# A change to a kernel

A Trainium2 kernel in raw Bass. Each change is traced through the code before it is run; then its result is given, and at the end why.

## The inputs

From the reference program:

~~~python
D_MODEL = 1024
BATCH = 1
SEQ = 512
DEPTH = 1
N_META = 16
M_HEADS = 4
M_HEAD_DIM = D_MODEL // 8
M_WIDTH = M_HEADS * M_HEAD_DIM
M_CHUNK = 64
CONV_WIDTH = 4
A_HEADS = 8
A_HEAD_DIM = D_MODEL // 16
A_WIDTH = A_HEADS * A_HEAD_DIM
KV_RANK = D_MODEL // 8
IDX_HEADS = 4
IDX_DIM = 64
IDX_SCALE = (IDX_HEADS * IDX_DIM) ** -0.5
TOPK_MAX = 256
Q_BLOCK = 128
REL_BUCKETS = 32
REL_MAX_EXACT = 16
REL_MAX_DIST = 128
N_EXPERTS = 16
N_GROUPS = 4
TOPK_EXPERTS = 2
D_EXPERT = D_MODEL // 2
DN_ALPHA = (2 * DEPTH) ** 0.25
DN_BETA = (8 * DEPTH) ** -0.25
IN_SPLITS = (M_WIDTH, M_WIDTH, M_WIDTH, M_WIDTH, M_HEADS, M_HEADS,
             A_WIDTH, KV_RANK, IDX_HEADS * IDX_DIM, IDX_DIM, IDX_HEADS,
             D_MODEL, D_MODEL)
N_IN = sum(IN_SPLITS)
kernel_name = 'hybrid_mlstm_dsa_moe_deepnorm'
_drawn_inputs = setup_inputs
def setup_inputs(seed: int = 0) -> dict:
    key = jax.random.key(seed)
    ks = jax.random.split(key, 26)
    nrm = lambda k, shape, s: jax.random.normal(k, shape, jnp.float32) * s
    gain = lambda k, shape: 1.0 + nrm(k, shape, 0.02)
    L, D, E = DEPTH, D_MODEL, N_EXPERTS
    b_if = jnp.concatenate([nrm(ks[5], (L, M_HEADS), 0.1),
                            jnp.linspace(3.0, 6.0, M_HEADS)[None] + nrm(ks[6], (L, M_HEADS), 0.1)], axis=-1)
    return {
        'x': nrm(ks[0], (BATCH, SEQ, D), 1.0),
        'meta_tokens': nrm(ks[1], (N_META, D), 1.0),
        'ln_in_g': gain(ks[2], (D,)),
        'ln_in_b': nrm(ks[3], (D,), 0.02),
        'w_in': nrm(ks[4], (L, D, N_IN), D ** -0.5),
        'conv_w': nrm(ks[7], (L, CONV_WIDTH, 2 * M_WIDTH), CONV_WIDTH ** -0.5),
        'b_if': b_if,
        'mnorm_g': gain(ks[8], (L, M_WIDTH)),
        'kv_norm_g': gain(ks[9], (L, KV_RANK)),
        'w_uk': nrm(ks[10], (L, A_HEADS, KV_RANK, A_HEAD_DIM), KV_RANK ** -0.5),
        'w_uv': nrm(ks[11], (L, A_HEADS, KV_RANK, A_HEAD_DIM), KV_RANK ** -0.5),
        'w_branch_m': nrm(ks[12], (L, M_WIDTH, D), M_WIDTH ** -0.5),
        'w_branch_a': nrm(ks[13], (L, A_WIDTH, D), A_WIDTH ** -0.5),
        'w_out': nrm(ks[14], (L, D, D), D ** -0.5 * DN_BETA),
        'ln1_g': gain(ks[15], (L, D)),
        'ln1_b': nrm(ks[16], (L, D), 0.02),
        'w_router': nrm(ks[17], (D, E), D ** -0.5),
        'b_router': nrm(ks[18], (E,), 0.01),
        'w_gate': nrm(ks[19], (L, E, D, D_EXPERT), D ** -0.5),
        'w_up': nrm(ks[20], (L, E, D, D_EXPERT), D ** -0.5),
        'w_down': nrm(ks[21], (L, E, D_EXPERT, D), D_EXPERT ** -0.5 * DN_BETA),
        'ln2_g': gain(ks[22], (L, D)),
        'ln2_b': nrm(ks[23], (L, D), 0.02),
        'rel_bias': nrm(ks[24], (REL_BUCKETS, A_HEADS), 0.2),
    }
def setup_inputs(seed=0):
    import zlib
    import numpy as np
    out = dict(_drawn_inputs(seed))
    spreads = {}
    factors = {'mnorm_g': 4.464, 'kv_norm_g': 4.53, 'ln2_g': 2.823, 'ln2_b': 2.909}
    for name, (base, spread) in spreads.items():
        noise = np.random.default_rng([zlib.crc32(name.encode()), seed]).standard_normal(out[name].shape)
        drawn = base * np.exp(spread * noise) if base else spread * noise
        out[name] = jnp.asarray(drawn.astype(out[name].dtype))
    for name, factor in factors.items():
        out[name] = (out[name] * factor).astype(out[name].dtype)
    return out
~~~

## The kernel

This version passes the check below. Parts that the changes do not touch are left out, as marked.

~~~python
import math
from contextlib import ExitStack
import numpy as np
import concourse.bass as bass
from concourse import mybir
F32 = mybir.dt.float32
F32R = mybir.dt.float32r
F16 = mybir.dt.float16
BF16 = mybir.dt.bfloat16
I32 = mybir.dt.int32
U32 = mybir.dt.uint32
ALU = mybir.AluOpType
ACT = mybir.ActivationFunctionType
AX = mybir.AxisListType
P = 128
D = 1024
KC = D // P
S = 512
TT = S // P
# ... lines 20 to 24 left out
AH, AD = 8, 64
# ... lines 26 to 28 left out
BUCKETS, MAX_EXACT, MAX_DIST = 32, 16, 128
NE, GROUPS, EG = 16, 4, 4
F = 512
# ... lines 32 to 44 left out
LISTS = TILES_E * NE
NO_TOKEN = 2 * S
STRIP = T
FX = STRIP + P - 1 + 1
def bucket_of(dist):
    n = np.maximum(dist, 0)
    nf = np.maximum(n, MAX_EXACT).astype(np.float32)
    large = MAX_EXACT + (np.log(nf / np.float32(MAX_EXACT)) / np.float32(math.log(MAX_DIST / MAX_EXACT))
                         * np.float32(BUCKETS - MAX_EXACT)).astype(np.int32)
    return np.where(n < MAX_EXACT, n, np.minimum(large, BUCKETS - 1))
class Chain:
    def __init__(self, eng, sem):
        self.eng, self.sem, self.n = eng, sem, 0
    def __call__(self, ins):
        self.n += 1
        ins.then_inc(self.sem, 1)
# ... lines 61 to 67 stand in the diff
        def at(name, shape, dtype, kb):
            return nc.alloc_sbuf_tensor_at(name, shape, dtype, offset=base + int(kb * 1024))
        def sem(name):
            return ctx.enter_context(nc.semaphore(name))
# ... lines 72 to 75 left out
        def little(name, shape, dtype=F32):
            nonlocal small_at
            n = int(np.prod(shape[1:])) * (2 if dtype in (BF16, F16) else 4)
# ... lines 79 to 121 left out
        rconst = little("rconst", [P, 2 * NE + GROUPS])
        entry = little("entry", [P, 2 * TT], I32)
        chosen = little("chosen", [P, TT, NE], BF16)
        weight = little("weight", [P, 2, TT])
        dest = little("dest", [P, 2 * TT], I32)
        source_row = little("source_row", [P, LISTS], I32)
        result_row = little("result_row", [P, LISTS], I32)
        now_source = little("now_source", [P, 2], I32)
        now_result = little("now_result", [P, 2], I32)
        most = little("most", [P, 1], I32)
        wr = little("wr", [P, KC, NE])
        A0 = 62.0
# ... lines 134 to 175 left out
        gates = [at(f"gate{i}", [P, S], F32, A0 + (69.5 + 2 * i if i < 12 else 108 + 2 * (i - 12))) for i in range(2 * KC)]
# ... lines 177 to 182 left out
        h1 = at("h1", [P, TT, D], F32, A0 + 120.5)
        yT_hi = at("yT_hi", [P, KC, S], F32R, A0)
        yT_lo = at("yT_lo", [P, KC, S], F32R, A0 + 16)
        h1T = at("h1T", [P, 2, D], F32, 48)
        g1 = at("g1", [P, D], F32, A0 + 136.5)
        b1 = at("b1", [P, D], F32, A0 + 140.5)
# ... lines 189 to 197 stand in the diff
        xg = [at(f"xg{i}", [P, D], F32, x) for i, x in enumerate((24, 48))]
        xe_hi = at("xe_hi", [P, KC, P], F32R, 28)
        xe_lo = at("xe_lo", [P, KC, P], F32R, 32)
        gate = at("gate", [P, F], F32, 36)
        hid = at("hid", [P, F], F32, 38)
        hd_hi = at("hd_hi", [P, F // P, P], F32R, 40)
        hd_lo = at("hd_lo", [P, F // P, P], F32R, 42)
        ye = [at(f"ye{i}", [P, D], F32, x) for i, x in enumerate((44, 52))]
        o_xe = at("o_xe", [P, KC, P], F32, 28)
        o_hd = at("o_hd", [P, F // P, P], F32, 40)
# ... lines 208 to 211 left out
        bank = [ctx.enter_context(nc.psum_tensor(f"bank{i}", [P, 512], F32)) for i in range(4)]
        wide = [ctx.enter_context(nc.psum_tensor(f"wide{i}", [P, 1024], F32)) for i in range(2)]
        bank += [wide[0][:, 0:512], wide[0][:, 512:1024], wide[1][:, 0:512], wide[1][:, 512:1024]]
        names = """
# ... lines 216 to 231 left out
            late_consts z_added var1_ready rstd1_ready h1n_ready h1t_done h1t_used h1t_out logit_ready h1_ready h1_stored
            logits_r_done scores_ready chosen_ready  dest_ready  listed lists_loaded lists_ready
            m_hi_ready m_lo_ready m_used xe_done xe_hi_ready xe_lo_ready gate_ready hid_ready hd_done
            hd_hi_ready hd_lo_ready y_out passed pool_move all_scattered alpha_ready
# ... lines 236 to 245 left out
        def proj(c0, n, to=0):
# ... lines 247 to 286 left out
        def expert_unit(e, part):
            if part < 4:
                w = a["w_gate" if part < 2 else "w_up"][0]
                half = w[bass.ds(e, 1), (part % 2) * (D // 2):(part % 2 + 1) * (D // 2), :]
                return half.rearrange("o (k p) n -> p (o k) n", p=P)
            half = a["w_down"][0][bass.ds(e, 1), :, (part % 2) * (D // 2):(part % 2 + 1) * (D // 2)]
# ... lines 293 to 295 left out
        def _(sp):
            sp.dma_start(relb[:, :], a["rel_bias"]).then_inc(q["table_in"], 16)
            sp.dma_start(oneh[:, :], onehot).then_inc(q["table_in"], 16)
# ... lines 299 to 316 left out
            sp.dma_start(gbc[:, :], bcast_rows(a["ln_in_g"], D)).then_inc(q["load_late"], 16)
            sp.dma_start(bbc[:, :], bcast_rows(a["ln_in_b"], D)).then_inc(q["load_late"], 16)
            sp.dma_start(kvg[:, :], bcast_rows(a["kv_norm_g"], R)).then_inc(q["load_late"], 16)
            load(2)
            load(3)
            for i in range(TT):
                sp.wait_ge(q["h_ready"], i + 1)
                sp.dma_start(h_dram[i * P:(i + 1) * P, :], xn[:, i, :]).then_inc(q["h_stored"], 16)
# ... lines 325 to 335 left out
            for h in range(AH):
                src = bass.AP(tensor=table_dram.tensor, offset=table_dram.offset + h * P * FX + P - 1,
# ... lines 338 to 340 left out
            for u in range(U_GATE + 2, NU):
                load(u)
                if u == U_BR + 2:
                    sp.wait_ge(q["heads_lo"], 2 * MH)
                    for i in range(TT):
                        sp.dma_start(h1[:, i, :], h_dram[i * P:(i + 1) * P, :]).then_inc(q["h_loaded"], 16)
            sp.dma_start(list_dram.rearrange("(p x) o -> p (x o)", p=P), no_token).then_inc(q["late_consts"], 16)
            sp.dma_start(ln1g[:, :], a["ln1_g"][0].rearrange("(c p) -> p c", p=P), allow_slow_non_contiguous=True).then_inc(q["late_consts"], 16)
# ... lines 349 to 354 stand in the diff
            sp.dma_start(b1[:, :], bcast_rows(a["ln1_b"][0], D)).then_inc(q["late_consts"], 16)
            def m_load(e, part, slot):
                sp.dma_start(m_raw[slot][:, :].rearrange("p (c n) -> p c n", c=4), expert_unit(e, part)).then_inc(m_loaded[slot], 16)
# ... lines 358 to 362 left out
            order += [(NE - 1, 4), (NE - 1, 5)]
            for u in range(MR):
# ... lines 365 to 371 stand in the diff
                for slot in range(MR):
                    e, part = order[MR + slot]
                    sp.wait_ge(q["m_lo_ready"], j * MR + (slot + 1 - MR))
                    m_load(j * 2 + (e - 2), part, slot)
            for slot in range(MR):
# ... lines 377 to 383 stand in the diff
                with sp.Fori(0, LISTS - NE) as w:
                    sp.wait_ge(q["o_free"], w + 1)
# ... lines 386 to 390 left out
            for i in range(TT):
                sp.dma_start(y1[:, i, :], y_dram[i * P:(i + 1) * P, :]).then_inc(x_loaded[i], 16)
                sp.dma_start(y2[:, i, :], y_dram[S + i * P:S + (i + 1) * P, :]).then_inc(x_loaded[i], 16)
            for i in range(TT):
                sp.wait_ge(q["out_ready"], i + 1)
                sp.dma_start(out[0, i * P:(i + 1) * P, :], h1[:, i, :]).then_inc(q["out_stored"], 16)
            sp.wait_ge(q["out_stored"], 16 * TT)
        @block.gpsimd
        def _(pool):
# ... lines 400 to 419 left out
            for h in range(MH):
                step(nc.gpsimd.tensor_copy(sel_row[64:68, h, :], ident[64:68, 64 + h:65 + h].to_broadcast([MH, P])))
# ... lines 422 to 434 left out
            for i in range(TT):
                pool.wait_ge(q["xn_ready"], i + 1)
                step(nc.gpsimd.tensor_tensor(xn[:, i, :], xn[:, i, :], gbc[:, :], ALU.mult))
                nc.gpsimd.tensor_tensor(xn[:, i, :], xn[:, i, :], bbc[:, :], ALU.add).then_inc(q["h_ready"], 1)
# ... lines 439 to 446 left out
            nc.gpsimd.memset(v_ext[:, :, :, P:P + 1], 1.0).then_inc(q["const_done"], 1)
            pool.wait_ge(q["const_done"], 3)
# ... lines 449 to 470 stand in the diff
                nc.gpsimd.tensor_copy(now_source[:, slot:slot + 1], source_row[:, bass.ds(e, 1)]).then_inc(q["pool_move"], 1)
                pool.wait_ge(q["pool_move"], done + 1)
                pool.sem_inc(q["passed"], 1)
                pool.indirect_dma_start(xg[slot][:, :], None, h1_dram[:, :], bass.IndirectOffsetOnAxis(ap=now_source[:, slot:slot + 1].bitcast(U32), axis=0)).then_inc(sem or gathered[slot], 16)
            def scatter(e, done, slot, sem=None):
                nc.gpsimd.tensor_copy(now_result[:, slot:slot + 1], result_row[:, bass.ds(e, 1)]).then_inc(q["pool_move"], 1)
                pool.wait_ge(q["pool_move"], done + 1)
                pool.sem_inc(q["passed"], 1)
                pool.indirect_dma_start(y_dram[:, :], bass.IndirectOffsetOnAxis(ap=now_result[:, slot:slot + 1].bitcast(U32), axis=0),
                                        ye[slot][:, :], None, bounds_check=2 * S - 1, oob_is_err=False).then_inc(sem or scattered[slot], 16)
            pool.wait_ge(q["z_part"], 4 * TT)
# ... lines 482 to 491 stand in the diff
            pool.wait_ge(q["xe_done"], 3)
            gather(4, 4, 0)
# ... lines 494 to 509 left out
                pool.wait_ge(scattered[(e - 1) % 2], 16 * ((e - 1) // 2 + 1))
                pool.sem_inc(q["ye_free"], 1)
# ... lines 512 to 517 stand in the diff
                    pool.wait_ge(q["o_act"], w * 4 + 4)
                    pool.sem_inc(q["passed"], 1)
                    scatter(w + NE, w * 2 + (2 * NE + 2), 0, q["o_scattered"])
# ... lines 521 to 530 left out
        def _(act):
# ... lines 532 to 537 left out
            def tables_out(h0):
                for h in (h0, h0 + 1):
# ... lines 540 to 542 left out
                    nc.scalar.activation(ftab[:, h % 2, :], wide[h % 2][:, 0:FX], ACT.Copy).then_inc(q["table_out"], 1)
                for h in (h0, h0 + 1):
                    act.wait_ge(q["table_out"], h + 1)
                    act.dma_start(table_dram[h], ftab[:, h % 2, :]).then_inc(table_stored[h % 2], 16)
# ... lines 547 to 733 left out
            def m_split_hi(n, j=0):
                slot = n % MR
                act.wait_ge(m_loaded[slot], j * 16 + 16 * (n // MR + 1))
                if n >= MS:
# ... lines 738 to 744 stand in the diff
                    act.wait_ge(q["h1t_used"], i - 1)
                nc.scalar.activation(h1T[:, i % 2, :], wide[i % 2][:, :], ACT.Copy).then_inc(q["h1t_out"], 1)
# ... lines 747 to 753 stand in the diff
            act.wait_ge(q["logit_ready"], 1)
            nc.scalar.activation(tmp_r[0][:, :, :], tmp_r[3][:, :, :], ACT.Sigmoid).then_inc(q["scores_ready"], 1)
            def xe_hi_out(e):
                act.wait_ge(q["xe_done"], e + 1)
                nc.scalar.activation(xe_hi[:, :, :], wide[1][:, :].rearrange("p (c x) -> p c x", c=KC), ACT.Copy).then_inc(q["xe_hi_ready"], 1)
            def silu_gate(e, used):
                act.wait_ge(q["m_used"], used)
                nc.scalar.activation(gate[:, :], bank[0][:, :], ACT.Silu).then_inc(q["gate_ready"], 1)
            def hd_hi_out(e):
                act.wait_ge(q["hd_done"], e + 1)
                nc.scalar.activation(hd_hi[:, :, :], bank[3][:, :].rearrange("p (c x) -> p c x", c=F // P), ACT.Copy).then_inc(q["hd_hi_ready"], 1)
            def result_out(slot, used, stored):
                act.wait_ge(q["m_used"], used)
# ... lines 767 to 774 stand in the diff
            m_split_hi(4)
            xe_hi_out(1)
            m_split_hi(5)
# ... lines 778 to 788 left out
            with act.Fori(0, NE // 2 - 1) as j:
                expert_act(j, 0)
                expert_act(j, 1)
# ... lines 792 to 798 stand in the diff
                with act.Fori(0, LISTS - NE) as w:
                    act.wait_ge(q["o_pe"], w * 4 + 1)
                    nc.scalar.activation(o_xe[:, :, :], wide[1][:, :].rearrange("p (c x) -> p c x", c=KC), ACT.Copy).then_inc(q["o_act"], 1)
                    act.wait_ge(q["o_pe"], w * 4 + 2)
                    nc.scalar.activation(gate[:, :], bank[0][:, :], ACT.Silu).then_inc(q["o_act"], 1)
                    act.wait_ge(q["o_pe"], w * 4 + 3)
                    nc.scalar.activation(o_hd[:, :, :], bank[3][:, :].rearrange("p (c x) -> p c x", c=F // P), ACT.Copy).then_inc(q["o_act"], 1)
                    act.wait_ge(q["o_pe"], w * 4 + 4)
                    nc.scalar.activation(ye[0][:, :], wide[0][:, :], ACT.Copy).then_inc(q["o_act"], 1)
            for i in range(TT):
                act.wait_ge(q["rstd2_ready"], i + 1)
                act.wait_ge(q["norm2_ready"], i + 1)
                nc.scalar.activation(h1[:, i, :], h1[:, i, :], ACT.Identity, bias=shift2[:, i:i + 1], scale=rstd1[:, i:i + 1]).then_inc(q["gain_ready"], 1)
        @block.tensor
        def _(pe):
# ... lines 814 to 838 left out
            def tables(h0):
                for h in (h0, h0 + 1):
                    if h >= 2:
                        pe.wait_ge(q["table_out"], h - 1)
                    rb = relb[:, h:h + 1].to_broadcast([BUCKETS, P])
                    nc.tensor.matmul(wide[h % 2][:, 0:512], rb, oneh[:, 0:512], start=True, stop=True)
                    nc.tensor.matmul(wide[h % 2][:, 512:FX], rb, oneh[:, 512:FX], start=True, stop=True).then_inc(q["table_done"], 1)
# ... lines 846 to 969 left out
            def logits(n):
                qb = n // 2
                nr = P * (qb + 1)
                for i in range(4):
# ... lines 974 to 977 left out
                    o = wide[m % 2]
# ... lines 979 to 1054 left out
            def router(i):
                pe.wait_ge(q["h1t_out"], i + 1)
# ... lines 1057 to 1059 left out
            for i in range(TT):
                pe.wait_ge(q["h1n_ready"], i + 1)
                if i == 0:
                    pe.wait_ge(q["z_added"], TT)
                if i >= 2:
                    pe.wait_ge(q["h1t_out"], i - 1)
                for c in range(KC):
                    mm = nc.tensor.transpose(wide[i % 2][:, c * P:(c + 1) * P], h1[:, i, c * P:(c + 1) * P], ident[:, :])
                mm.then_inc(q["h1t_done"], 1)
# ... lines 1069 to 1079 stand in the diff
            for j in range(TT):
                mm = nc.tensor.matmul(bank[1][:, TT * NE:(TT + 1) * NE], ones_b[:, :], chosen[:, j, :], start=(j == 0), stop=(j == TT - 1))
            mm.then_inc(q["logits_r_done"], 1)
            def m_unit(u, s, outp, part, x_hi, x_lo):
# ... lines 1084 to 1090 left out
                mm.then_inc(q["m_used"], 1)
            def tokens(slot, count):
                pe.wait_ge(gathered[slot], count)
                for c in range(KC):
                    mm = nc.tensor.transpose(wide[1][:, c * P:(c + 1) * P], xg[slot][:, c * P:(c + 1) * P], ident[:, :])
                mm.then_inc(q["xe_done"], 1)
            def hidden(e):
                pe.wait_ge(q["hid_ready"], e + 1)
# ... lines 1099 to 1109 stand in the diff
                e, n = j * 2 + (1 + s), MU * (1 + s)
                pe.wait_ge(q["xe_lo_ready"], j * 2 + (2 + s))
                m_unit(j * MR + (n - 1), 1, bank[0][:, :], 0, xe_hi, xe_lo)
                m_unit(j * MR + n, 2, bank[0][:, :], 1, xe_hi, xe_lo)
                m_unit(j * MR + (n + 1), 0, bank[1][:, :], 0, xe_hi, xe_lo)
                m_unit(j * MR + (n + 2), 1, bank[1][:, :], 1, xe_hi, xe_lo)
                tokens(s, j * 16 + 32)
                pe.wait_ge(q["hd_lo_ready"], j * 2 + (1 + s))
                pe.sem_inc(q["passed"], 1)
                pe.wait_ge(q["y_out"], j * 2 + (1 + s))
                m_unit(j * MR + (n + 3), 2, bank[4][:, :], None, hd_hi, hd_lo)
                m_unit(j * MR + (n + 4), 0, bank[5][:, :], None, hd_hi, hd_lo)
# ... lines 1122 to 1124 left out
                expert_pe(j, 1)
            expert_pe(NE // 2 - 1, 0)
            pe.wait_ge(q["hd_lo_ready"], NE)
# ... lines 1128 to 1133 stand in the diff
                with pe.Fori(0, LISTS - NE) as w:
                    pe.wait_ge(q["o_gathered"], w * 16 + 16)
                    for c in range(KC):
                        mm = nc.tensor.transpose(wide[1][:, c * P:(c + 1) * P], xg[0][:, c * P:(c + 1) * P], ident[:, :])
# ... lines 1138 to 1147 left out
                    for c in range(F // P):
                        mm = nc.tensor.transpose(bank[3][:, c * P:(c + 1) * P], hid[:, c * P:(c + 1) * P], ident[:, :])
# ... lines 1150 to 1156 left out
        def _(dve):
            step = Chain(dve, q["vec_step"])
            v = nc.vector
            def split_lo(u):
# ... lines 1161 to 1163 left out
                v.tensor_tensor(w_lo[:, u % SPL, :], raw[:, u % RAW, :], w_hi[:, u % SPL, :].bitcast(F32), ALU.subtract).then_inc(q["lo_ready"], 1)
            tiles = [(xn[:, i, :], P) for i in range(TT)] + [(xm[:, :], META)]
            for i, (x, n) in enumerate(tiles):
# ... lines 1167 to 1170 left out
                v.tensor_scalar(mv[0:n, i, 1:2], mv[0:n, i, 1:2], LN_EPS, None, ALU.add).then_inc(q["var_ready"], 1)
# ... lines 1172 to 1175 left out
            v.tensor_scalar(xm[:, :], xm[:, :], mv[0:META, TT, 0:1], rstd[0:META, TT:TT + 1], ALU.subtract, ALU.mult).then_inc(q["xm_ready"], 1)
            for c in range(KC):
# ... lines 1178 to 1180 left out
                if c % 2:
# ... lines 1182 to 1185 left out
                    step(v.tensor_scalar(tmpT[:, 1, :], bank[4 + c % 4][:, :], lng[:, c:c + 1], lnb[:, c:c + 1], ALU.mult, ALU.add))
                v.tensor_tensor(hT_lo[:, c, META:T], tmpT[:, c % 2, :], hT_hi[:, c, META:T].bitcast(F32), ALU.subtract).then_inc(q["lo_x"], 1)
            dve.wait_ge(q["xt_done"], KC + 1)
            wide_c = lambda t: t[:, :].rearrange("p (c o) -> p c o", o=1).to_broadcast([P, KC, META])
            step(v.tensor_tensor(tmpM[:, :, :], bank[2][:, 0:KC * META].rearrange("p (c x) -> p c x", c=KC), wide_c(lng), ALU.mult))
            v.tensor_tensor(tmpM[:, :, :], tmpM[:, :, :], wide_c(lnb), ALU.add).then_inc(q["affine_m"], 1)
            dve.wait_ge(q["hi_x"], KC + 1)
            v.tensor_tensor(hT_lo[:, :, 0:META], tmpM[:, :, :], hT_hi[:, :, 0:META].bitcast(F32), ALU.subtract).then_inc(q["lo_x"], 1)
            split_lo(1)
            dve.wait_ge(q["css_ready"], 1)
            step(v.tensor_scalar(css[:, 0:TT], css[:, 0:TT], 1.0 / R, RMS_EPS, ALU.mult, ALU.add))
            v.tensor_scalar(css[0:META, TT:TT + 1], css[0:META, TT:TT + 1], 1.0 / R, RMS_EPS, ALU.mult, ALU.add).then_inc(q["cvar_ready"], 1)
# ... lines 1198 to 1206 left out
            step(v.tensor_scalar(rows[96:100, 1, :], smallT[96:100, :], bif[96:100, 0:1], 0.0, ALU.add, ALU.min))
            step(v.tensor_tensor(rows[96:100, 1, :], rows[96:100, 1, :], rows[96:100, 0, :], ALU.subtract))
            step(v.tensor_tensor_scan(rows[64:68, 0, :], rows[96:100, 1, :], rows[96:100, 2, :], 0.0, ALU.add, ALU.add))
            step(v.scalar_tensor_tensor(out=rows[64:68, 1, :], in0=smallT[64:68, :], scalar=bif[64:68, 0:1], in1=rows[64:68, 0, :],
                                        op0=ALU.add, op1=ALU.subtract))
            step(v.tensor_tensor_scan(rows[64:68, 2, :], rows[64:68, 1, :], rows[64:68, 1, :], 0.0, ALU.max, ALU.max))
            step(v.tensor_tensor(rows[64:68, 0, :], rows[64:68, 0, :], rows[64:68, 2, :], ALU.add))
            v.tensor_scalar(rows[64:68, 2, :], rows[64:68, 2, :], -1.0, None, ALU.mult).then_inc(q["m_ready"], 1)
            dve.wait_ge(q["wt_done"], 1)
            v.tensor_scalar(widx[:, :, :], bank[2][:, 448:480].rearrange("p (i x) -> p i x", i=TT)[:, :, 4:8],
                            float((IH * ID) ** -0.5), None, ALU.mult).then_inc(q["widx_ready"], 1)
            dve.wait_ge(q["widx_ready"], 1)
            split_lo(3)
            def index_sum(n):
                qb, w = n + 1, P * (n + 2)
                for i in range(IH):
# ... lines 1223 to 1229 left out
                    else:
                        v.scalar_tensor_tensor(out=score[:, 0:w], in0=relu[:, i, 0:w], scalar=wi, in1=score[:, 0:w],
                                               op0=ALU.mult, op1=ALU.add).then_inc(q["relu_used"], 1)
# ... lines 1233 to 1291 left out
            for h in range(MH):
# ... lines 1293 to 1296 left out
                v.tensor_tensor(md[:, :].rearrange("p (i x) -> p i x", i=TT), bank[3][:, :].rearrange("p (i x) -> p i x", i=TT),
                                tri, ALU.add).then_inc(q["md_ready"], 1)
# ... lines 1299 to 1317 left out
            v.tensor_scalar(hvar[:, :], hvar[:, :], LN_EPS, None, ALU.add).then_inc(q["hvar_ready"], 1)
# ... lines 1319 to 1321 left out
            for i in range(TT):
                for h in range(MH):
                    x = i * MH + h
                    v.tensor_scalar(hn[:, i, h * P:(h + 1) * P], num[:, i, h, 0:P], hmv[:, x, 0:1], hscl[:, x:x + 1],
                                    ALU.subtract, ALU.mult).then_inc(q["hn_ready"], 1)
# ... lines 1327 to 1331 left out
            def biased(n):
                qb = n // 2
                w = META + P * (qb + 1)
                for i in range(4):
# ... lines 1336 to 1339 left out
                    v.tensor_tensor_reduce(out=prob[:, h, 0:w], in0=wide[(4 * n + i) % 2][:, 512 - META:512 - META + w],
                                           in1=strips[:, h, STRIP - w:STRIP], scale=-1.0, scalar=3.0e38, op0=ALU.add, op1=ALU.min,
# ... lines 1342 to 1363 left out
            for i in range(MH):
                dve.wait_ge(q["heads_hi"], i + 1)
                v.tensor_tensor(hm_lo[:, i, :], oT[:, i, :], hm_hi[:, i, :].bitcast(F32), ALU.subtract).then_inc(q["heads_lo"], 1)
            for i in range(MH):
# ... lines 1368 to 1370 left out
                v.tensor_tensor(ha_lo[:, i, :], h_aT[:, i, :], ha_hi[:, i, :].bitcast(F32), ALU.subtract).then_inc(q["heads_lo"], 1)
            for g in range(2, 8):
                split_lo(U_GATE + g + 2)
            for half in range(2):
# ... lines 1375 to 1380 left out
                for i in range(4):
# ... lines 1382 to 1387 left out
                    v.tensor_tensor(yf[:, c % 2, :], yf[:, c % 2, :], ytmp[:, i, :], ALU.add).then_inc(q["y_ready"], 1)
                    dve.wait_ge(q["y_hi"], c + 1)
                    v.tensor_tensor(yT_lo[:, c, :], yf[:, c % 2, :], yT_hi[:, c, :].bitcast(F32), ALU.subtract).then_inc(q["y_lo"], 1)
# ... lines 1391 to 1395 left out
            def m_split_lo(n, j=0):
                dve.wait_ge(q["m_hi_ready"], j * MR + (n + 1))
                v.tensor_tensor(m_lo[n % MS][:, :], m_raw[n % MR][:, :], m_hi[n % MS][:, :].bitcast(F32), ALU.subtract).then_inc(q["m_lo_ready"], 1)
            def h1n(i):
                dve.wait_ge(q["rstd1_ready"], i + 1)
                v.tensor_scalar(h1[:, i, :], h1[:, i, :], mv1[:, i, 0:1], rstd1[:, i:i + 1], ALU.subtract, ALU.mult).then_inc(q["h1n_ready"], 1)
# ... lines 1402 to 1404 left out
            def affine2(i):
                dve.wait_ge(q["gain_ready"], i + 1)
                if i == 0:
# ... lines 1408 to 1414 stand in the diff
                for i in range(TT):
                    dve.wait_ge(q["z_part"], 8 * half + 4 + i + 1)
                    part = h1[:, i, half * 512:(half + 1) * 512]
                    v.scalar_tensor_tensor(out=part, in0=part, scalar=ALPHA, in1=bank[i if half else 4 + i][:, :], op0=ALU.mult, op1=ALU.add).then_inc(q["z_added"], 1)
                    dve.wait_ge(q["z_added"], 4 * half + i + 1)
                    if half:
                        for hh in range(2):
                            step(v.bn_stats(stats[:, i, hh, :], h1[:, i, hh * 512:(hh + 1) * 512]))
                        step(v.bn_aggr(mv1[:, i, :], stats[:, i, :, :].rearrange("p a b -> p (a b)")))
                        v.tensor_scalar(mv1[:, i, 1:2], mv1[:, i, 1:2], LN_EPS, None, ALU.add).then_inc(q["var1_ready"], 1)
                        if i:
                            h1n(i - 1)
# ... lines 1427 to 1439 stand in the diff
            order16, index16, order4 = over_t(rconst[:, 0:NE]), over_t(rconst[:, NE:2 * NE]), over_t(rconst[:, 2 * NE:2 * NE + GROUPS])
            full = lambda t: t[:, :, :]
            step(v.tensor_tensor(full(sel), full(scores), over_t(brout[:, :]), ALU.add))
            by4 = lambda t: t[:, :, :].rearrange("p i (g x) -> p (i g) x", g=GROUPS)
            pair = pairs[:, :, :]
            step(v.tensor_tensor(pair[:, :, 0:3], by4(sel)[:, :, 0:3], by4(sel)[:, :, 1:4], ALU.add))
            step(v.tensor_tensor(pair[:, :, 3:5], by4(sel)[:, :, 0:2], by4(sel)[:, :, 2:4], ALU.add))
            step(v.tensor_tensor(pair[:, :, 5:6], by4(sel)[:, :, 0:1], by4(sel)[:, :, 3:4], ALU.add))
            step(v.tensor_reduce(grp.rearrange("p i g -> p (i g)"), pair, AX.X, ALU.max))
            def first_max(dst, src, order, tmp, n):
                step(v.tensor_reduce(gm, src, AX.X, ALU.max))
                step(v.tensor_tensor(tmp, src, gm.to_broadcast([P, TT, n]), ALU.is_equal))
                step(v.tensor_tensor(tmp, tmp, order, ALU.mult))
                step(v.tensor_reduce(gm, tmp, AX.X, ALU.max))
                step(v.tensor_tensor(dst, tmp, gm.to_broadcast([P, TT, n]), ALU.is_equal))
            first_max(grp, grp, order4, grp2, GROUPS)
            step(v.tensor_scalar(grp2, grp, -1.0, 1e30, ALU.add, ALU.mult))
            each = lambda t: t.rearrange("p i (g o) -> p (i g) o", o=1).to_broadcast([P, TT * GROUPS, EG])
            step(v.tensor_tensor(by4(pick), by4(sel), each(grp), ALU.mult))
            step(v.tensor_tensor(by4(pick), by4(pick), each(grp2), ALU.add))
            first_max(full(one1), full(pick), order16, full(t0), NE)
# ... lines 1461 to 1470 stand in the diff
            step(v.scalar_tensor_tensor(out=full(t2), in0=rank_i[:, :, :], scalar=float(NE - P * LISTS), in1=full(t2), op0=ALU.mult, op1=ALU.add))
            for k, one in enumerate((one1, one2)):
                step(v.tensor_tensor(full(t0), full(t2), full(one), ALU.mult))
                step(v.tensor_reduce(gm, full(t0), AX.X, ALU.add))
                ins = v.tensor_copy(dest[:, k * TT:(k + 1) * TT], gm.rearrange("p i o -> p (i o)"))
                if k == 0:
# ... lines 1477 to 1482 stand in the diff
            step(v.tensor_tensor(gm, weight[:, 0, :].rearrange("p (i o) -> p i o", o=1), weight[:, 1, :].rearrange("p (i o) -> p i o", o=1), ALU.add))
            step(v.reciprocal(gm, gm))
# ... lines 1485 to 1505 stand in the diff
            def expert_dve(j, s):
                e, n = j * 2 + (1 + s), MU * (1 + s)
                hd_lo_out(j * 2 + s)
                for i in range(4):
                    m_split_lo(n + i, j)
                hidden_out(e, j * MR + (n + 2))
                xe_lo_out(e + 1)
                m_split_lo(n + 4, j)
                m_split_lo(n + 5, j)
            with dve.Fori(0, NE // 2 - 1) as j:
                expert_dve(j, 0)
                expert_dve(j, 1)
            expert_dve(NE // 2 - 1, 0)
# ... lines 1519 to 1524 stand in the diff
                    v.tensor_tensor(hid[:, :], bank[1][:, :], gate[:, :], ALU.mult).then_inc(q["o_hid"], 1)
            for i in range(TT):
                dve.wait_ge(q["alpha_ready"], TT)
                dve.wait_ge(x_loaded[i], 48)
                for k, y in enumerate((y1, y2)):
                    step(v.scalar_tensor_tensor(out=h1[:, i, :], in0=y[:, i, :], scalar=weight[:, k, i:i + 1], in1=h1[:, i, :], op0=ALU.mult, op1=ALU.add))
                for hh in range(2):
                    step(v.bn_stats(stats[:, i, hh, :], h1[:, i, hh * 512:(hh + 1) * 512]))
                step(v.bn_aggr(mv1[:, i, :], stats[:, i, :, :].rearrange("p a b -> p (a b)")))
                v.tensor_scalar(mv1[:, i, 1:2], mv1[:, i, 1:2], LN_EPS, None, ALU.add).then_inc(q["var2_ready"], 1)
# ... lines 1535 to 1541 left out
def kernel(**inputs):
# ... lines 1543 to 1546 left out
    for name, value in inputs.items():
        value = np.ascontiguousarray(value)
        arrays["in_" + name] = value
        a[name] = nc.dram_tensor("in_" + name, value.shape, mybir.dt.from_np(value.dtype), kind="ExternalInput").ap()
    def const(name, value):
        arrays[name] = value
        return nc.dram_tensor(name, value.shape, mybir.dt.from_np(value.dtype), kind="ExternalInput").ap()
    distance = STRIP - 1 - np.arange(FX)
    onehot = (bucket_of(distance)[None, :] == np.arange(BUCKETS)[:, None]).astype(np.float32)
    oh = const("onehot", onehot)
    out = nc.dram_tensor("out", (1, S, D), F32, kind="ExternalOutput").ap()
    h_dram = nc.dram_tensor("h_dram", (S, D), F32, kind="Internal").ap()
    table_dram = nc.dram_tensor("table_dram", (AH, P, FX), F32, kind="Internal").ap()
    e = np.arange(NE)
    router_const = const("router_const", np.concatenate([NE - e, e, GROUPS - np.arange(GROUPS)]).astype(np.float32))
# ... lines 1562 to 1569 stand in the diff
~~~

## The check

Each version is built for the chip and then run in the instruction-level simulator with its race detector on. The run must end, and the outputs must be finite and agree with the reference within bounds. A version can fail by a data race, a semaphore race, a deadlock, NaN or inf, wrong values, a read of memory that it has not written, or a refusal by the build. The simulator fills memory that was never written with NaN and refuses most reads of bytes that still belong to an earlier tile.

## Change 1, to the kernel above

~~~diff
--- before.py
+++ after.py
@@ -61,7 +61,7 @@
         self.eng.wait_ge(self.sem, self.n)
 def bcast_rows(ap, n, offset=0):
     return bass.AP(tensor=ap.tensor, offset=ap.offset + offset, ap=[[0, P], [1, n]])
-def build(nc, a, onehot, router_const, entries, no_token, out, h_dram, table_dram, h1_dram, list_dram, y_dram):
+def build(nc, a, onehot, router_const, entries, no_token, slot_numbers, out, h_dram, table_dram, h1_dram, list_dram, y_dram):
     w_in = a["w_in"][0].rearrange("(c p) n -> p c n", p=P)
     with ExitStack() as ctx:
         base = 16640
@@ -189,9 +189,12 @@
         tmp_r = [at(f"tmp_r{i}", [P, TT, NE], F32, 40 + i * 0.25) for i in range(12)]
         wrg = at("wrg", [P, KC, NE], F32, A0 + 144.5)
         grp_t = at("grp", [P, TT, GROUPS], F32, 43)
-        grp2_t = at("grp2", [P, TT, GROUPS], F32, 43.25)
-        pairs = at("pairs", [P, TT * GROUPS, 6], F32, 43.5)
-        rank_i = at("rank_i", [P, TT, NE], I32, 44)
+        grp2_t = at("grp2", [P, TT, GROUPS], F32, 43.0625)
+        pairs = at("pairs", [P, TT * GROUPS, 6], F32, 43.125)
+        rank_i = at("rank_i", [P, TT, NE], I32, 43.5)
+        facts = at("facts", [P, TT, NE, 2], F16, 43.75)
+        slots = [at(f"slots{i}", [P, TT, P], F16, 44 + i if i < 4 else 48 + i) for i in range(8)]
+        count_up = at("count_up", [P, P], F32, A0 + 145)
         m_raw = [at(f"m_raw{i}", [P, UNIT], F32, A0 + (32 + 8 * i if i < MR - 1 else 0)) for i in range(MR)]
         m_hi = [at(f"m_hi{i}", [P, UNIT], F32R, x) for i, x in enumerate((A0 + 8, A0 + 16, A0 + 24))]
         m_lo = [at(f"m_lo{i}", [P, UNIT], F32R, x) for i, x in enumerate((0, 8, 16))]
@@ -349,6 +352,7 @@
             sp.dma_start(ln1b[:, :], a["ln1_b"][0].rearrange("(c p) -> p c", p=P), allow_slow_non_contiguous=True).then_inc(q["late_consts"], 16)
             sp.dma_start(brout[:, :], bcast_rows(a["b_router"], NE)).then_inc(q["late_consts"], 16)
             sp.dma_start(rconst[:, :], bcast_rows(router_const, 2 * NE + GROUPS)).then_inc(q["late_consts"], 16)
+            sp.dma_start(count_up[:, :], bcast_rows(slot_numbers, P)).then_inc(q["late_consts"], 16)
             sp.dma_start(entry[:, :], entries).then_inc(q["late_consts"], 16)
             sp.dma_start(wr[:, :, :], a["w_router"].rearrange("(c p) n -> p c n", p=P)).then_inc(q["late_consts"], 16)
             sp.dma_start(g1[:, :], bcast_rows(a["ln1_g"][0], D)).then_inc(q["late_consts"], 16)
@@ -365,7 +369,8 @@
                 if u == MR - 1:
                     sp.wait_ge(q["z_part"], 4 * TT)
                 m_load(*order[u], u)
-            sp.wait_ge(q["h1_ready"], TT)
+            sp.wait_ge(q["h1_ready"], TT - 1)
+            sp.wait_ge(q["z_added"], 2 * TT + 1)
             sp.dma_start(g2[:, :], bcast_rows(a["ln2_g"][0], D)).then_inc(q["load_consts"], 16)
             sp.dma_start(b2[:, :], bcast_rows(a["ln2_b"][0], D)).then_inc(q["load_consts"], 16)
             with sp.Fori(1, MU * NE // MR - 1) as j:
@@ -377,7 +382,7 @@
                 u = MU * NE - MR + slot
                 sp.wait_ge(q["m_lo_ready"], u + 1 - MR)
                 m_load(*order[u], slot)
-            sp.wait_ge(q["lists_ready"], 1)
+            sp.wait_ge(q["lists_ready"], 4)
             over = sp.value_load(most[0:1, 0:1], min_val=0, max_val=S)
             with sp.If(over > P):
                 sp.wait_ge(q["m_lo_ready"], 6 * NE)
@@ -449,22 +454,16 @@
             pool.wait_ge(q["hvar_ready"], 1)
             nc.gpsimd.tensor_tensor(hscl[:, :], hvar[:, :], mhalf[:, :], ALU.pow).then_inc(q["hrs_ready"], 1)
             pool.wait_ge(q["hrs_ready"], 1)
-            pool.wait_ge(q["late_consts"], 16 * 9)
+            pool.wait_ge(q["late_consts"], 16 * 10)
             for i in range(TT):
                 pool.wait_ge(q["var1_ready"], i + 1)
                 nc.gpsimd.tensor_tensor(rstd1[:, i:i + 1], mv1[:, i, 1:2], mhalf[:, 0:1], ALU.pow).then_inc(q["rstd1_ready"], 1)
                 pool.wait_ge(q["rstd1_ready"], i + 1)
-            for i in range(TT):
+            for i in range(TT - 1):
                 pool.wait_ge(q["h1t_done"], i + 1)
                 step(nc.gpsimd.tensor_tensor(h1[:, i, :], h1[:, i, :], g1[:, :], ALU.mult))
                 nc.gpsimd.tensor_tensor(h1[:, i, :], h1[:, i, :], b1[:, :], ALU.add).then_inc(q["h1_ready"], 1)
                 pool.wait_ge(q["h1_ready"], i + 1)
-            pool.wait_ge(q["dest_ready"], 1)
-            for k in range(2 * TT):
-                pool.indirect_dma_start(list_dram[:, :], bass.IndirectOffsetOnAxis(ap=dest[:, k:k + 1].bitcast(U32), axis=0),
-                                        entry[:, k:k + 1], None).then_inc(q["listed"], 16)
-            pool.wait_ge(q["listed"], 16 * 2 * TT)
-            pool.dma_start(result_row[:, :], list_dram.rearrange("(p x) o -> p (x o)", p=P)).then_inc(q["lists_loaded"], 16)
             pool.wait_ge(q["lists_ready"], 1)
             pool.wait_ge(q["h1_stored"], 16 * TT)
             def gather(e, done, slot, sem=None):
@@ -482,10 +481,12 @@
             pool.sem_inc(q["ye_free"], 2)
             gather(0, 0, 0)
             gather(1, 1, 1)
+            pool.wait_ge(q["lists_ready"], 4)
             pool.wait_ge(q["xe_done"], 1)
             gather(2, 2, 0)
             pool.wait_ge(q["xe_done"], 2)
             gather(3, 3, 1)
+            pool.wait_ge(q["z_added"], 2 * TT + 1)
             for i in range(TT):
                 nc.gpsimd.tensor_tensor(h1[:, i, :], h1[:, i, :], alpha[:, 0:1].to_broadcast([P, D]), ALU.mult).then_inc(q["alpha_ready"], 1)
                 pool.wait_ge(q["alpha_ready"], i + 1)
@@ -512,6 +513,13 @@
             pool.wait_ge(scattered[(NE - 1) % 2], 16 * NE // 2)
             over = pool.value_load(most[0:1, 0:1], min_val=0, max_val=S)
             with pool.If(over > P):
+                pool.wait_ge(q["dest_ready"], 1)
+                for k in range(2 * TT):
+                    pool.indirect_dma_start(list_dram[:, :], bass.IndirectOffsetOnAxis(ap=dest[:, k:k + 1].bitcast(U32), axis=0),
+                                            entry[:, k:k + 1], None).then_inc(q["listed"], 16)
+                pool.wait_ge(q["listed"], 16 * 2 * TT)
+                pool.dma_start(result_row[:, :], list_dram.rearrange("(p x) o -> p (x o)", p=P)).then_inc(q["lists_loaded"], 16)
+                pool.wait_ge(q["lists_ready"], 5)
                 pool.sem_inc(q["o_free"], 1)
                 with pool.Fori(0, LISTS - NE) as w:
                     gather(w + NE, w * 2 + (2 * NE + 1), 0, q["o_gathered"])
@@ -738,7 +746,7 @@
                     act.wait_ge(q["m_used"], j * MR + (n + 1 - MS))
                 nc.scalar.activation(m_hi[n % MS][:, :], m_raw[slot][:, :], ACT.Copy).then_inc(q["m_hi_ready"], 1)
             act.wait_ge(q["z_part"], 4 * TT)
-            act.wait_ge(q["late_consts"], 16 * 9)
+            act.wait_ge(q["late_consts"], 16 * 10)
             for i in range(TT):
                 act.wait_ge(q["h1t_done"], i + 1)
                 if i >= 2:
@@ -747,7 +755,10 @@
                 if i < MS:
                     m_split_hi(i)
             def store_h1(i):
-                act.wait_ge(q["h1_ready"], i + 1)
+                if i < TT - 1:
+                    act.wait_ge(q["h1_ready"], i + 1)
+                else:
+                    act.wait_ge(q["z_added"], 2 * TT + 1)
                 act.dma_start(h1_dram[i * P:(i + 1) * P, :], h1[:, i, :]).then_inc(q["h1_stored"], 16)
             store_h1(0)
             store_h1(1)
@@ -767,8 +778,8 @@
                 act.wait_ge(q["ye_free"], stored)
                 nc.scalar.activation(ye[slot][:, :], wide[0][:, :], ACT.Copy).then_inc(q["y_out"], 1)
             act.sem_inc(q["y_out"], 1)
+            store_h1(3)
             store_h1(2)
-            store_h1(3)
             xe_hi_out(0)
             m_split_hi(3)
             silu_gate(0, 2)
@@ -792,7 +803,7 @@
             expert_act(NE // 2 - 1, 0)
             hd_hi_out(NE - 1)
             result_out(1, MU * NE, NE)
-            act.wait_ge(q["lists_ready"], 1)
+            act.wait_ge(q["lists_ready"], 4)
             over = act.value_load(most[0:1, 0:1], min_val=0, max_val=S)
             with act.If(over > P):
                 act.wait_ge(q["ye_free"], NE + 1)
@@ -1069,11 +1080,12 @@
                 if i:
                     router(i - 1).then_inc(q["h1t_used"], 1)
                 else:
-                    pe.wait_ge(q["late_consts"], 16 * 9)
+                    pe.wait_ge(q["late_consts"], 16 * 10)
                     for c in range(KC):
                         nc.tensor.matmul(bank[0][:, TT * NE:(TT + 1) * NE], ln1b[:, c:c + 1].to_broadcast([P, P]), wr[:, c, :], start=(c == 0), stop=(c == KC - 1))
             router(TT - 1).then_inc(q["logits_r_done"], 1)
             pe.wait_ge(q["chosen_ready"], 1)
+            pe.wait_ge(q["h1t_out"], TT)
             for i in range(TT):
                 for j in range(i + 1):
                     nc.tensor.matmul(bank[1][:, i * NE:(i + 1) * NE], (tri_rank if j == i else ones_b)[:, :], chosen[:, j, :], start=(j == 0), stop=(j == i))
@@ -1099,11 +1111,21 @@
                 for c in range(F // P):
                     mm = nc.tensor.transpose(bank[3][:, c * P:(c + 1) * P], hid[:, c * P:(c + 1) * P], ident[:, :])
                 mm.then_inc(q["hd_done"], 1)
+            def lists(e0, e1):
+                for e in range(e0, e1):
+                    pe.wait_ge(q["chosen_ready"], e + 2)
+                    for i in range(TT):
+                        mm = nc.tensor.matmul(bank[2][:, 2 * e:2 * e + 2], slots[e % 8][:, i, :], facts[:, i, e, :], start=(i == 0), stop=(i == TT - 1))
+                    mm.then_inc(q["logits_r_done"], 1)
+            lists(0, 2)
+            pe.wait_ge(q["lists_ready"], 2)
+            lists(2, 8)
             tokens(0, 16)
-            pe.wait_ge(q["dest_ready"], 1)
             pe.wait_ge(q["xe_lo_ready"], 1)
             for u in range(4):
                 m_unit(u + 1, u % MS, bank[u // 2][:, :], u % 2, xe_hi, xe_lo)
+                if u < 2:
+                    lists(8 + 4 * u, 12 + 4 * u)
             tokens(1, 16)
             hidden(0)
             def expert_pe(j, s):
@@ -1128,6 +1150,7 @@
             pe.wait_ge(q["y_out"], NE)
             m_unit(6 * NE - 1, 1, bank[4][:, :], None, hd_hi, hd_lo)
             m_unit(6 * NE, 2, bank[5][:, :], None, hd_hi, hd_lo)
+            pe.wait_ge(q["lists_ready"], 4)
             over = pe.value_load(most[0:1, 0:1], min_val=0, max_val=S)
             with pe.If(over > P):
                 pe.wait_ge(q["y_out"], NE + 1)
@@ -1408,7 +1431,7 @@
                     dve.wait_ge(q["load_consts"], 64)
                 step(v.tensor_tensor(h1[:, i, :], h1[:, i, :], g2[:, :], ALU.mult))
                 v.tensor_tensor(h1[:, i, :], h1[:, i, :], b2[:, :], ALU.add).then_inc(q["out_ready"], 1)
-            dve.wait_ge(q["late_consts"], 16 * 9)
+            dve.wait_ge(q["late_consts"], 16 * 10)
             step(v.tensor_tensor(wrg[:, :, :], wr[:, :, :], ln1g[:, :].rearrange("p (c o) -> p c o", o=1).to_broadcast([P, KC, NE]), ALU.mult))
             dve.wait_ge(q["h_loaded"], 16 * TT)
             for half in range(2):
@@ -1427,13 +1450,19 @@
             h1n(TT - 1)
             for u in range(MS):
                 m_split_lo(u)
-            dve.wait_ge(q["late_consts"], 16 * 9)
+            dve.wait_ge(q["h1t_done"], TT)
+            dve.wait_ge(q["late_consts"], 16 * 10)
+            step(v.tensor_tensor(h1[:, TT - 1, :], h1[:, TT - 1, :], g1[:, :], ALU.mult))
+            v.tensor_tensor(h1[:, TT - 1, :], h1[:, TT - 1, :], b1[:, :], ALU.add).then_inc(q["z_added"], 1)
+            step(v.tensor_scalar(facts[:, :, :, 0], entry[:, 0:TT].rearrange("p (i o) -> p i o", o=1).to_broadcast([P, TT, NE]), 1, None, ALU.add))
+            dve.wait_ge(q["late_consts"], 16 * 10)
             dve.wait_ge(q["logits_r_done"], 1)
             step(v.tensor_copy(tmp_r[4][:, 0, :], bank[0][:, TT * NE:(TT + 1) * NE]))
             v.tensor_tensor(tmp_r[3][:, :, :], bank[0][:, 0:TT * NE].rearrange("p (i x) -> p i x", i=TT),
                             tmp_r[4][:, 0, :].rearrange("p (o x) -> p o x", o=1).to_broadcast([P, TT, NE]), ALU.add).then_inc(q["logit_ready"], 1)
             dve.wait_ge(q["scores_ready"], 1)
             scores, sel, pick, one1, one2, t0, t1, t2 = tmp_r[:8]
+            t3, t4 = tmp_r[10], tmp_r[11]
             gm = tmp_r[9][:, :, 0:1]
             grp, grp2 = grp_t[:, :, :], grp2_t[:, :, :]
             over_t = lambda c: c.rearrange("p (o x) -> p o x", o=1).to_broadcast([P, TT, c.shape[1]])
@@ -1461,10 +1490,46 @@
             step(v.scalar_tensor_tensor(out=full(pick), in0=full(one1), scalar=-1e30, in1=full(pick), op0=ALU.mult, op1=ALU.add))
             first_max(full(one2), full(pick), order16, full(t0), NE)
             v.tensor_tensor(chosen[:, :, :], full(one1), full(one2), ALU.add).then_inc(q["chosen_ready"], 1)
+            def xe_lo_out(e):
+                dve.wait_ge(q["xe_hi_ready"], e + 1)
+                v.tensor_tensor(xe_lo[:, :, :], wide[1][:, :].rearrange("p (c x) -> p c x", c=KC), xe_hi[:, :, :].bitcast(F32), ALU.subtract).then_inc(q["xe_lo_ready"], 1)
+            def hidden_out(e, used):
+                dve.wait_ge(q["m_used"], used)
+                dve.wait_ge(q["gate_ready"], e + 1)
+                v.tensor_tensor(hid[:, :], bank[1][:, :], gate[:, :], ALU.mult).then_inc(q["hid_ready"], 1)
+            def hd_lo_out(e):
+                dve.wait_ge(q["hd_hi_ready"], e + 1)
+                v.tensor_tensor(hd_lo[:, :, :], bank[3][:, :].rearrange("p (c x) -> p c x", c=F // P), hd_hi[:, :, :].bitcast(F32), ALU.subtract).then_inc(q["hd_lo_ready"], 1)
+            step(v.tensor_copy(facts[:, :, :, 1], full(one2)))
             dve.wait_ge(q["logits_r_done"], 2)
-            step(v.tensor_copy(full(t1), bank[1][:, 0:TT * NE].rearrange("p (i x) -> p i x", i=TT)))
+            ranks = bank[1][:, 0:TT * NE].rearrange("p (i x) -> p i x", i=TT)
+            step(v.scalar_tensor_tensor(out=full(t3), in0=ranks, scalar=1.0, in1=chosen[:, :, :], op0=ALU.add, op1=ALU.mult))
+            def slots_of(e0, e1):
+                for e in range(e0, e1):
+                    if e >= 8:
+                        dve.wait_ge(q["logits_r_done"], 3 + e - 8)
+                    v.tensor_tensor(slots[e % 8][:, :, :], count_up[:, :].rearrange("p (o x) -> p o x", o=1).to_broadcast([P, TT, P]),
+                                    t3[:, :, e:e + 1].to_broadcast([P, TT, P]), ALU.is_equal).then_inc(q["chosen_ready"], 1)
+            def lists_out(e0, e1):
+                n = e1 - e0
+                dve.wait_ge(q["logits_r_done"], 2 + e1)
+                pair = bank[2][:, 2 * e0:2 * e1].rearrange("p (e x) -> p e x", x=2)
+                tok, second = pair[:, :, 0:1], pair[:, :, 1:2]
+                col = lambda t: t[:, e0:e1].rearrange("p (e o) -> p e o", o=1)
+                v.tensor_scalar(col(source_row), tok, -1.0, 0.0, ALU.add, ALU.max).then_inc(q["lists_ready"], 1)
+                w0, w1 = t4[:, 0, 0:n].rearrange("p (e o) -> p e o", o=1), t4[:, 1, 0:n].rearrange("p (e o) -> p e o", o=1)
+                step(v.tensor_scalar(w0, tok, 0.0, float(2 * NO_TOKEN), ALU.is_equal, ALU.mult))
+                step(v.tensor_tensor(w0, w0, tok, ALU.add))
+                step(v.tensor_scalar(w1, second, float(S), -1.0, ALU.mult, ALU.add))
+                v.tensor_tensor(col(result_row), w0, w1, ALU.add).then_inc(q["lists_ready"], 1)
+            slots_of(0, 2)
+            lists_out(0, 2)
+            step(v.tensor_copy(full(t1), ranks))
             step(v.tensor_reduce(gm[:, 0, :], bank[1][:, TT * NE:(TT + 1) * NE], AX.X, ALU.max))
             step(v.tensor_copy(most[:, :], gm[:, 0, :]))
+            slots_of(2, 8)
+            xe_lo_out(0)
+            slots_of(8, NE)
             step(v.scalar_tensor_tensor(out=full(t2), in0=full(t1), scalar=float(LISTS), in1=index16, op0=ALU.mult, op1=ALU.add))
             step(v.tensor_copy(rank_i[:, :, :], full(t1)))
             step(v.tensor_scalar(rank_i[:, :, :], rank_i[:, :, :], P.bit_length() - 1, None, ALU.logical_shift_right))
@@ -1477,6 +1542,10 @@
                     step(ins)
             ins.then_inc(q["dest_ready"], 1)
             dve.wait_ge(q["dest_ready"], 1)
+            step(v.memset(source_row[:, NE:NE + 1], 0))
+            lists_out(2, NE)
+            m_split_lo(3)
+            m_split_lo(4)
             for k, one in enumerate((one1, one2)):
                 step(v.tensor_tensor(full(t0), full(scores), full(one), ALU.mult))
                 step(v.tensor_reduce(weight[:, k, :], full(t0), AX.X, ALU.add))
@@ -1485,21 +1554,6 @@
             for k in range(2):
                 w1 = weight[:, k, :].rearrange("p (i o) -> p i o", o=1)
                 step(v.tensor_tensor(w1, w1, gm, ALU.mult))
-            dve.wait_ge(q["lists_loaded"], 16)
-            v.tensor_scalar(source_row[:, :], result_row[:, :], S - 1, None, ALU.bitwise_and).then_inc(q["lists_ready"], 1)
-            def xe_lo_out(e):
-                dve.wait_ge(q["xe_hi_ready"], e + 1)
-                v.tensor_tensor(xe_lo[:, :, :], wide[1][:, :].rearrange("p (c x) -> p c x", c=KC), xe_hi[:, :, :].bitcast(F32), ALU.subtract).then_inc(q["xe_lo_ready"], 1)
-            def hidden_out(e, used):
-                dve.wait_ge(q["m_used"], used)
-                dve.wait_ge(q["gate_ready"], e + 1)
-                v.tensor_tensor(hid[:, :], bank[1][:, :], gate[:, :], ALU.mult).then_inc(q["hid_ready"], 1)
-            def hd_lo_out(e):
-                dve.wait_ge(q["hd_hi_ready"], e + 1)
-                v.tensor_tensor(hd_lo[:, :, :], bank[3][:, :].rearrange("p (c x) -> p c x", c=F // P), hd_hi[:, :, :].bitcast(F32), ALU.subtract).then_inc(q["hd_lo_ready"], 1)
-            xe_lo_out(0)
-            m_split_lo(3)
-            m_split_lo(4)
             hidden_out(0, 4)
             xe_lo_out(1)
             m_split_lo(5)
@@ -1519,6 +1573,8 @@
             hd_lo_out(NE - 1)
             over = dve.value_load(most[0:1, 0:1], min_val=0, max_val=S)
             with dve.If(over > P):
+                dve.wait_ge(q["lists_loaded"], 16)
+                v.tensor_scalar(source_row[:, :], result_row[:, :], S - 1, None, ALU.bitwise_and).then_inc(q["lists_ready"], 1)
                 dve.wait_ge(q["y_out"], NE + 1)
                 with dve.Fori(0, LISTS - NE) as w:
                     dve.wait_ge(q["o_act"], w * 4 + 2)
@@ -1562,8 +1618,9 @@
     p = np.arange(P)[:, None]
     entries = const("entries", (np.arange(2 * TT)[None, :] * P + p).astype(np.int32))
     no_token = const("no_token", (NO_TOKEN + LISTS * p + np.arange(LISTS)[None, :]).astype(np.int32))
+    slot_numbers = const("slot_numbers", (1 + np.arange(P)).astype(np.float32))
     h1_dram = nc.dram_tensor("h1_dram", (S, D), F32, kind="Internal").ap()
     list_dram = nc.dram_tensor("list_dram", (P * LISTS, 1), I32, kind="Internal").ap()
     y_dram = nc.dram_tensor("y_dram", (2 * S, D), F32, kind="Internal").ap()
-    build(nc, a, oh, router_const, entries, no_token, out, h_dram, table_dram, h1_dram, list_dram, y_dram)
+    build(nc, a, oh, router_const, entries, no_token, slot_numbers, out, h_dram, table_dram, h1_dram, list_dram, y_dram)
     return run(nc, [arrays], core_ids=[0]).results[0]["out"]
~~~

### Trace

1. Hunks in order.
   - `build` gains `slot_numbers`.
   - `grp2_t`, `pairs` and `rank_i` are packed closer; `facts`, `slots[0..7]` and `count_up` are new.
   - SP adds a `late_consts` load, now waits `h1_ready` 3 plus `z_added` 9 before g2/b2, and waits `lists_ready` 4.
   - Pool normalises three h1 tiles, loses the list scatter (moved under `If(over > P)`), and waits `lists_ready` 4 and `z_added` 9.
   - Act stores tile 3 before tile 2, on `z_added` 9.
   - PE adds an `h1t_out` wait and `lists`, and drops its `dest_ready` wait.
   - DVE scales h1[3], builds `facts`, `t3` and `slots`, reads bank[2] into the row lists, and moves three helpers and two splits.
   - The kernel function adds the constant.

2. Space, in KiB from base. `grp` is 4·4·4 = 64 B, 43 to 43.0625. `grp2` ends at 43.125. `pairs` is 16·6·4 = 384 B and ends at 43.5. `rank_i` is 256 B and ends at 43.75. `facts` is 4·16·2·2 = 256 B and ends at 44. Each `slots` tile is 4·128·2 = 1024 B: numbers 0 to 3 fill 44 to 48, numbers 4 to 7 fill 52 to 56. `tmp_r[11]` ends at 43. `count_up` starts where `wrg` ends, A0+145 = 207, and ends at 207.5: 16640 + 212480 = 229120 bytes, against 224 KiB = 229376. It fits by 256 bytes. Whether an earlier phase has a buffer at A0+145 is in left-out lines; the printed ones show none.

3. Do the slots overwrite something live? Numbers 4 to 7 cover h1T's second half, last read by `router(3)`. DVE writes them in `slots_of(2, 8)`, after `logits_r_done` 2, which follows that router on PE. Numbers 0 to 3 cover ye0, and 4 to 7 cover ye1. Act writes ye0 only after the down units of expert 0, which PE issues after `lists(12, 16)`. The Trainium skill's TensorE page says matmuls complete in program order, so m_used covers those reads. xg1 is 48 to 52 and misses both groups.

4. Is `facts` written too early? DVE writes it after `h1t_done` 4, with `z_part` complete, so the output-projection matmuls are finished. hd_lo later covers 42 to 44, but `hd_lo_out(0)` needs hd_hi_ready, hence `hidden(0)`, which PE issues after all lists. The same chain protects `t3`, `t4` and the weight temporaries from hd_hi, since DVE issues `hidden_out(0, 4)` after them.

5. Late constants: no_token, ln1g, ln1b, brout, rconst, count_up, entry, wr, g1, b1 are ten, so 160. All printed waits say `16 * 10`.

6. h1 tile 3. DVE waits `h1t_done` 4, multiplies by g1 as a step, then adds b1 and raises `z_added` from 8 to 9. Act's `store_h1(3)` waits 9. Pool's three tiles leave `h1_ready` at 3, and the act waits for tiles 0 to 2 need 1 to 3. SP reloads over possible g1/b1 space only after both engines have finished. Pool's alpha multiply follows `h1_stored` 64 and z_added 9. The reversed store order does not matter, because the full count 64 is awaited.

7. Semaphore counts. `chosen_ready`: 1 for chosen, then e+2 for expert e; PE waits e+2. `logits_r_done`: 1 router, 2 ranks, e+3 per list. `slots_of` at e=8 waits 3, i.e. list 0 done; at e=15 it waits 10, list 7 done. `lists_out(0, 2)` waits 4; `lists_out(2, 16)` waits 18. `lists_ready`: 1 sources 0-1, 2 results 0-1, 3 and 4 for the rest. Each has one incrementing engine per span and rises in order.

8. Can it deadlock?
   - PE does lists 0-1, waits lists_ready 2, and does lists 2-7. DVE delivers those slots before `xe_lo_out(0)`, so neither blocks.
   - Pool gathers tile 0 on lists_ready 1 and h1_stored 64. Act's stores of 3 and 2 precede `xe_hi_out(0)`. PE's `tokens(0, 16)` then leads to xe_hi and xe_lo.
   - DVE continues with slots 8-15, needing only list 7.
   - PE unit 1 uses m_lo 1; lists 8-11 wait chosen_ready 10 to 13; unit 2; lists 12-15 wait up to 17; unit 3 uses the third ready split. Unit 4 needs `m_split_lo(3)`, which DVE reaches after logits_r_done 18, already raised. Its hi half needs m_used 1. No cycle.

9. PSUM. Removing `dest_ready` raises a question: can units 3 and 4 overwrite bank[1] while DVE reads ranks? The `t1` copy and the `most` reduction are steps before `xe_lo_out(0)`, and PE waits xe_lo_ready 1. Closed. In bank[2], does PE write columns 4.. while DVE reads 0..3? PE waits lists_ready 2, raised after the stepped reads. The second read waits for all sixteen lists, and no printed expert unit targets bank[2]. wide[1] was read by the act copy of h1T[3]; the new `h1t_out` 4 wait precedes `tokens(0, 16)`. Each list group starts with first_mm and ends before the next begins, so cleared bits lose nothing.

10. Values. Ranks start at 0 (the old destination used them directly), so `t3` = rank+1 if chosen, else 0; count_up is 1..128. A slot matches one token or none. facts[0] = token+1, at most 512, exact in fp16; sums are fp32. Token 0, first choice: tok 1, source 0, result 0+1−1 = 0. Token 511, second choice: 512 + 512 − 1 = 1023 = 2S−1. Empty slot: source max(−1, 0) = 0; result 2048 − 1 = 2047, beyond the bound, dropped.

11. Operand rules. `t3` takes ranks from PSUM and chosen from SBUF, `w0 + tok` likewise: one PSUM input each. Slots and facts are both F16 for PE. Nothing new on Pool touches PSUM.

12. Unwritten rows? The last `expert_pe(7, 0)` takes tokens for list 16, so source_row column 16 is gathered; the stepped memset fills it before lists_ready 4, which Pool awaits before gather(2). Columns 0 and 1 are ready at lists_ready 1. result_row columns 0..15 are complete at 4, before any scatter. In `lists_out(2, 16)`, t4 needs 14 of 16 columns, and its previous reader precedes many stepped DVE instructions.

13. `most` is written before lists_ready 4; SP, act and PE wait for 4, Pool already has. In overflow, Pool scatters lists, loads result_row after its own moves, and DVE waits lists_loaded 16 then raises 5. Pool waits 5. The earlier source readers were awaited through pool_move before that load.

14. Nothing printed is found at fault. The riskiest new access is the expert units' writes to bank[1] without dest_ready, closed by `pe.wait_ge(q["xe_lo_ready"], 1)`. The remaining doubt is hidden occupants near A0+145. The forecast is a pass.

Verdict before the run: it passes the check (chance of passing: 82 in 100).

### Result

The version passed the check.

## Why change 1 passed

A near version read memory that it had not written, or went out of bounds:

~~~text
RuntimeError: Attempt to read data for sbuf tensor source_row_96 (id: 53) accessed memory that's uninitialized
~~~

From that version to this one:

~~~diff
--- before.py
+++ after.py
@@ -1543,4 +1543,5 @@
             ins.then_inc(q["dest_ready"], 1)
             dve.wait_ge(q["dest_ready"], 1)
+            step(v.memset(source_row[:, NE:NE + 1], 0))
             lists_out(2, NE)
             m_split_lo(3)
~~~

The change stops filling all of `source_row` with one `bitwise_and` over the loaded lists. On the normal path, apart from the memset, only `lists_out(0, 2)` and `lists_out(2, NE)` write it now, so columns 0 to 15. One more column is read. The closing `expert_pe(NE // 2 - 1, 0)` runs `tokens(s, j * 16 + 32)` with s = 0 and j = 7, so it waits for 144 on `gathered[0]`. That is nine gathers: lists 0, 2, and so on up to 16. The ninth copies `source_row[:, bass.ds(e, 1)]` at column 16.

`step(v.memset(source_row[:, NE:NE + 1], 0))` gives that column index 0, a valid row of `h1_dram`. The memset is stepped before `lists_out(2, NE)`, and Pool passes `pool.wait_ge(q["lists_ready"], 4)` before `gather(2, 2, 0)`, so the order holds.

The near version differs only by lacking this line, and its message names `source_row`. The reader is likely the Pool copy in `gather`, whose loop is left out. In the kernel before the change, `source_row[:, :]` was written whole before `lists_ready` 1. The deciding rule, that a copy's read of SBUF bytes never written is refused, comes from the stated check and the message. The near version on a chip was not run; its gather passes no `bounds_check`.

The trace in hindsight. Step 12 decided it: it finds the extra gather of column 16 and the memset that fills it before `lists_ready` reaches 4. It inferred that gather from the PE count, since Pool's loop is left out.

Step 4 is false where it says the chain "protects `t3`, `t4` and the weight temporaries from hd_hi". `t3` and `t4` are `tmp_r[10]` and `tmp_r[11]`, at 42.5 to 43, inside hd_lo (42 to 44); hd_hi covers 40 to 42. The chain through `hidden(0)` orders both writes, so the close stands.

Step 10's zero-based ranks rest on `tri_rank`, whose lines are left out. The pass supports them, and it settles for the simulator step 2's doubt about hidden occupants near A0+145. Step 14 named the bank[1] writes as riskiest, not this column.

To carry over. When a write of a whole index table is replaced by writes of column ranges, count every reader's index, including a pipeline's extra prefetch past the last item, and find who writes that column before it is read.
